# A change to a kernel

A Trainium2 kernel in raw Bass. Each change is traced through the code before it is run; then its result is given, and at the end why.

## The inputs

From the reference program:

~~~python
D_MODEL = 1024
BATCH = 1
SEQ = 256
DEPTH = 1
N_META = 16
SSD_EXPAND = 2
D_INNER = SSD_EXPAND * D_MODEL
SSD_HEADDIM = 64
SSD_HEADS = D_INNER // SSD_HEADDIM
SSD_GROUPS = 4
SSD_HPG = SSD_HEADS // SSD_GROUPS
D_STATE = 128
CONV_K = 4
CONV_DIM = D_INNER + 2 * SSD_GROUPS * D_STATE
CHUNK = 256
DT_MIN = 1e-3
DT_MAX = 1e-1
MLA_HEADS = 16
QK_NOPE = 64
QK_ROPE = 32
V_HEAD = 64
Q_LORA = 384
KV_LORA = 256
ROPE_THETA = 10000.0
Q_BLOCK = 128
N_EXPERTS = 32
TOP_K = 4
D_EXPERT = D_MODEL
SWIGLU_ALPHA = 1.702
SWIGLU_LIMIT = 7.0
MOE_BLOCK = 256
EPS = 1e-5
MLA_EPS = 1e-6
IN_SPLITS = [
    D_INNER,
    D_INNER + CONV_DIM,
    D_INNER + CONV_DIM + SSD_HEADS,
    D_INNER + CONV_DIM + SSD_HEADS + Q_LORA,
    D_INNER + CONV_DIM + SSD_HEADS + Q_LORA + KV_LORA + QK_ROPE,
]
IN_COLS = IN_SPLITS[-1] + 2 * D_MODEL
kernel_name = "meta_ssd_mla_gated_moe_block"
~~~

The reference program's inputs, by name, type and shape:

~~~text
x: float32 [1, 256, 1024]
meta_tokens: float32 [16, 1024]
norm_mix: float32 [1, 1024]
w_in: float32 [1, 1024, 7872]
conv_w: float32 [1, 4, 3072]
conv_b: float32 [1, 3072]
dt_bias: float32 [1, 32]
a_log: float32 [1, 32]
d_skip: float32 [1, 32]
ssd_norm: float32 [1, 2048]
w_ssd_out: float32 [1, 2048, 1024]
q_norm: float32 [1, 384]
w_uq: float32 [1, 384, 1536]
kv_norm: float32 [1, 256]
w_ukv: float32 [1, 256, 2048]
w_o: float32 [1, 1024, 1024]
w_out: float32 [1, 1024, 1024]
norm_ffn: float32 [1, 1024]
w_router: float32 [1, 1024, 32]
b_router: float32 [1, 32]
w_mlp1: float32 [1, 32, 1024, 2048]
b_mlp1: float32 [1, 32, 2048]
w_mlp2: float32 [1, 32, 1024, 1024]
b_mlp2: float32 [1, 32, 1024]
norm_final: float32 [1024]
~~~

## The kernel

This version passes the check below. Parts that the changes do not touch are left out, as marked.

~~~python
import concourse.bass as bass
from concourse import mybir
from contextlib import ExitStack
F32 = mybir.dt.float32
F32R = mybir.dt.float32r
I32 = mybir.dt.int32
ALU = mybir.AluOpType
ACT = mybir.ActivationFunctionType
AX = mybir.AxisListType
P = 128
D = 1024
KD = D // P
NMETA, SEQ = 16, 256
NB = 3
L = NMETA + SEQ
# ... lines 16 to 22 left out
MH = 16
NOPE, ROPE, VH = 64, 32, 64
QH = NOPE + ROPE
QL, KVL = 384, 256
KQ, KKV = QL // P, KVL // P
# ... lines 28 to 30 left out
SLOTS = 64
EPS, MLA_EPS = 1e-5, 1e-6
ALPHA, LIMIT = 1.702, 7.0
NEG = -1.0e30
# ... lines 35 to 44 left out
SLABS += [(f"so{i}", NX * 256) for i in range(4)] + [(f"wout{i}", KD * 512) for i in range(2)]
SLAB = {name: i for i, (name, _) in enumerate(SLABS)}
SLOT_OF = {"dkv": 0, "qa": 1, "B": 2, "C": 0, "uq0": 1, "uq1": 2, "ukv": 0, "xs0": 1, "xs1": 2, "xs2": 1, "xs3": 2, "z0": 1}
# ... lines 48 to 51 left out
NSLOT, SLOT = 6, 4096
PIECE = KD * P
NSPLIT = 3
UNIT = 4096
# ... lines 56 to 70 left out
def meta_ssd_mla_moe(nc, x, meta, slabs, vecs, rows, wts, b1, b2, out):
    ctx = ExitStack()
    with ctx:
        def sb(name, cols, dt=F32):
            return ctx.enter_context(nc.sbuf_tensor(name, [P, cols], dt))
        IN_WORK = NSLOT * SLOT
        overlays, end = {}, 0
# ... lines 78 to 84 stand in the diff
                    lent.enter_context(nc.sbuf_tensor(f"before_{name}", [P, at - end], F32))
                overlays[name] = lent.enter_context(nc.sbuf_tensor(name, [P, n], F32R))
                end = at + n
        ring = sb("ring", NSLOT * SLOT)
# ... lines 89 to 92 left out
        ones = sb("ones", P)
# ... lines 94 to 100 left out
        bank = [ctx.enter_context(nc.psum_tensor(f"bank{i}", [P, 512], F32)) for i in range(8)]
        def w(at, n):
            return work[:, at:at + n]
        def sm(at, n):
            return small[:, at:at + n]
# ... lines 106 to 108 left out
        hn_hi = overlays["hn_hi"][:, :].rearrange("p (k t) -> p k t", k=KD)
        hn_lo = overlays["hn_lo"][:, :].rearrange("p (k t) -> p k t", k=KD)
        AT_hi, head_row = overlays["AT_hi"], overlays["head_row"]
# ... lines 112 to 115 left out
        attn_hi = overlays["attn_hi"][:, :].rearrange("p (k t) -> p k t", k=KD)
        attn_lo = overlays["attn_lo"][:, :].rearrange("p (k t) -> p k t", k=KD)
        split = [overlays[f"split{i}"][:, :].rearrange("p (i k n) -> p i k n", i=2, k=KD) for i in range(NSPLIT)]
# ... lines 119 to 145 left out
        y2_lo = overlays["y2_lo"][:, :].rearrange("p (c t) -> p c t", c=NX)
        y2_hi = [overlays[f"y2_hi{i // 8}"][:, (i % 8) * SEQ:(i % 8 + 1) * SEQ] for i in range(NX)]
        xdt = w(R + 9216, 768).rearrange("p (i b t) -> p i b t", i=2, b=NB)
        ztanh = w(R + 9984, 512).rearrange("p (i t) -> p i t", i=2)
        zcopy = w(R + 10496, 512).rearrange("p (i t) -> p i t", i=2)
        ysq = w(R + 4096, 1024).rearrange("p (i t) -> p i t", i=4)
        zw = w(9216, 256)
# ... lines 153 to 158 stand in the diff
        xres = w(9216, 2048).rearrange("p (b d) -> p b d", b=2)
        h1 = xres
        xn = w(17920, 2048).rearrange("p (b d) -> p b d", b=2)
        xnT = w(4096, 2048).rearrange("p (b k t) -> p b k t", b=2, k=KD)
        hsq = w(3072, 1024).rearrange("p (i d) -> p i d", i=2)
        ex = w(R + 10752, 64).rearrange("p (b e) -> p b e", b=2)
        rest = w(R + 10816, 64).rearrange("p (b e) -> p b e", b=2)
        nf = w(6144, 1024)
# ... lines 167 to 188 left out
        ssx, ssk, ssq = sm(0, 3), sm(3, 3), sm(6, 2)
        rsx, rsk, rsq = sm(8, 3), sm(11, 3), sm(14, 2)
        dtv, dta, dt = sm(16, 96), sm(112, 96), sm(208, 96)
        dA, As = sm(304, 96), sm(400, 96)
        AT = sm(496, 256)
        negA = sm(752, 32)
        rmax, nmax = sm(784, 2), sm(786, 4).rearrange("p (i b) -> p i b", i=2)
        rsum = sm(790, 4).rearrange("p (i b) -> p i b", i=2)
        rinv = sm(794, 2)
        kr = w(R + 6912, 192).rearrange("p (i b r) -> p i b r", i=4, b=NB)
# ... lines 199 to 205 stand in the diff
        rsn = sm(564, 2)
        ssh4 = sm(560, 4).rearrange("p (b n) -> p b n", b=2)
        PW = sm(624, 132).rearrange("p (i e) -> p i e", i=4)
        ssh, rsh, cmax = sm(796, 2), sm(798, 2), sm(800, 1)
        nrt = sm(801, 3)
        rsxq = sm(804, 2)
        root2, ms2, eps_col, spare = sm(97, 2), sm(99, 2), sm(101, 1), sm(102, 1)
        def sem(name):
            return ctx.enter_context(nc.semaphore(name))
        vec_in, x_in = sem("vec_in"), [sem(f"x_in{b}") for b in range(NB)]
        slab_in = [sem(f"slab_in{i}") for i in range(3)]
        hn_hi_ready, hn_lo_ready, hi_ready, lo_ready = sem("hn_hi_ready"), sem("hn_lo_ready"), sem("hi_ready"), sem("lo_ready")
        so_half, attn_hi_ready, y2_hi_ready, y2_lo_ready = sem("so_half"), sem("attn_hi_ready"), sem("y2_hi_ready"), sem("y2_lo_ready")
        xres_in, rows_in, bias_in = sem("xres_in"), sem("rows_in"), sem("bias_in")
# ... lines 220 to 228 left out
        proj_done, proj_read = sem("proj_done"), sem("proj_read")
# ... lines 230 to 234 left out
        k_done, q_done, kT_ready, qT_ready = sem("k_done"), sem("q_done"), sem("kT_ready"), sem("qT_ready")
# ... lines 236 to 239 left out
        zw_ready = sem("zw_ready")
        diff2_ready, AT_hi_ready, AT_lo_ready = sem("diff2_ready"), sem("AT_hi_ready"), sem("AT_lo_ready")
        acum_done, diff_ready, decay_exp, sc_ready = sem("acum_done"), sem("diff_ready"), sem("decay_exp"), sem("sc_ready")
        xtr_done, xdt_ready = sem("xtr_done"), sem("xdt_ready")
# ... lines 244 to 249 stand in the diff
        xn_trans, xnT_ready = sem("xn_trans"), sem("xnT_ready")
        rsn_ready, mask_ready, w_trans = sem("rsn_ready"), sem("mask_ready"), sem("w_trans")
        logits_done, top_ready, top_exp, route_ready = sem("logits_done"), sem("top_ready"), sem("top_exp"), sem("route_ready")
        pos_done, wT_ready, count_ready = sem("pos_done"), sem("wT_ready"), sem("count_ready")
        moe_zero, moe_step = sem("moe_zero"), sem("moe_step")
# ... lines 255 to 264 left out
        UNITS = [("dkv", b) for b in ORDER] + [("qa", b) for b in (1, 2)]
        UNITS += [("cv", c) for c in range(8)] + [("q", i) for i in range(8)] + [("v", i) for i in range(6)]
        UNITS += [("cv", 8 + c) for c in range(NX)] + [("z", c) for c in range(NX)] + [("g", c) for c in range(16)]
        U = {key: u for u, key in enumerate(UNITS)}
        def slab(name):
            at = SLOT_OF[name] * SLOT
            return ring[:, at:at + SLABS[SLAB[name]][1]]
        def arrived(name):
            s = SLOT_OF[name]
            return slab_in[s], 16 * (NEIGHBOURS[s].index(name) + 1)
        PIECES = [(("B", "C", "xs0", "xs1", "xs2", "xs3")[c // 4], c % 4, (proj_done, U["cv", c] + 1)) for c in range(24)]
        PIECES += [(f"z{c // 4}", c % 4, (proj_done, U["z", c] + 1)) for c in range(NX)]
# ... lines 277 to 289 stand in the diff
        w1_odd = [w(at, UNIT) for at in ODD_AT]
# ... lines 291 to 297 stand in the diff
            n = 2 * (u // 3) + u % 3
            return (None, None) if u % 3 == 2 else (n // 4, n % 4)
        block = ctx.enter_context(nc.Block())
        @block.sync
        def _(sp):
# ... lines 303 to 309 left out
            def load_w1(e, u, odd):
                buf, arrival = (w1_odd, w1_odd_in) if odd else (w1_sb, w1_in)
                sp.dma_start(buf[u], unit_of(e, u)).then_inc(arrival[u], 16)
            def load_w2(e, c):
                sp.dma_start(w2_sb[c], unit_of(e, W1_UNITS + c)).then_inc(w2_in[c], 16)
            def load_extra(i):
                half = unit_of(1, W1_UNITS)[:, i * (UNIT // 2):(i + 1) * (UNIT // 2)]
                sp.dma_start(extra[i], half).then_inc(extra_in[i], 16)
            for i, (name, n) in enumerate(SLABS):
# ... lines 319 to 322 left out
                sp.dma_start(slab(name), slabs[:, OFF[i]:OFF[i] + n]).then_inc(slab_in[s], 16)
                if name == "g0":
                    load_w1(1, 0, True)
                elif name == "so2":
                    sp.wait_ge(proj_done, len(UNITS))
# ... lines 328 to 332 left out
                    load_w1(0, 0, False)
                    load_extra(0)
                elif name == "so3":
# ... lines 336 to 338 left out
                    for n in range(2):
                        sp.dma_start(nfin[n], rows[:, D + n * 512:D + (n + 1) * 512]).then_inc(rows_in, 16)
            TURN = 11
            def load_up(e, t, odd):
                for u in range(W1_UNITS):
# ... lines 344 to 347 left out
                    load_w1(e, u, odd)
            def load_down(e, t):
                sp.wait_ge(down_used, t)
                load_w2(e, 0)
                sp.wait_ge(down_done, t)
                load_w2(e, 1)
# ... lines 354 to 370 stand in the diff
            load_w1(1, 3, True)
            load_up(2, 2, 0)
            load_up(3, 3, 1)
# ... lines 374 to 412 left out
        def _(pool):
            steps = 0
            def link(ins):
                nonlocal steps
                steps += 1
                ins.then_inc(pool_step, 1)
                pool.wait_ge(pool_step, steps)
# ... lines 420 to 422 left out
            pool.memset(sm(0, 16), 0.0)
# ... lines 424 to 427 left out
            pool.tensor_tensor(ident2[:, :], ident[:, 0:E + 1], ident[:, E:2 * E + 1], ALU.add)
            link(pool.memset(ones[:, :], 1.0))
# ... lines 430 to 439 left out
            for c in range(NX):
                pool.wait_ge(proj_read, U["z", c] + 1)
                link(pool.tensor_scalar(ztanh[:, c % 2, :], ztanh[:, c % 2, :], 1.0, None, ALU.add))
# ... lines 443 to 445 left out
            pool.wait_ge(diff_ready, NX)
            pool.wait_ge(diff2_ready, NX)
            pool.memset(PW[:, :, :], -1.0).then_inc(moe_zero, 1)
# ... lines 449 to 462 stand in the diff
        def _(a):
            a.wait_ge(meta_zero, 1)
            for b in ORDER:
                n = BLOCKS[b][1]
                a.wait_ge(x_in[b], 16 if b else 32)
                a.activation(junk[0:n, b, :], xtok[0:n, b, :], ACT.Square, accum_out=ssx[0:n, b:b + 1]).then_inc(x_squared, 1)
            def unit(kind, i):
                u = U[kind, i]
                a.wait_ge(proj_done, u + 1)
                return bank[u % 2]
            def hn_hi_of(i):
                a.wait_ge(hnN_ready, i + 1)
                a.activation(hn_hi[:, 4 * i:4 * i + 4, :], hnN[:, 4 * i:4 * i + 4, :], ACT.Copy).then_inc(hn_hi_ready, 1)
            def hi_of(p):
                a.wait_ge(*arrived(PIECES[p][0]))
                if p >= NSPLIT:
                    a.wait_ge(*PIECES[p - NSPLIT][2])
                a.activation(split[p % NSPLIT][:, 0], piece(p), ACT.Copy).then_inc(hi_ready, 1)
            for i, b in enumerate(ORDER):
# ... lines 482 to 484 left out
                a.activation(junk2[0:n, b * KVL:(b + 1) * KVL], ps[0:n, HEADS_S:HEADS_S + KVL], ACT.Square,
                             scale=rsx[0:n, b:b + 1], accum_out=ssk[0:n, b:b + 1])
                a.activation(mid[0:n, b, :], ps[0:n, 0:DKV], ACT.Copy, scale=rsx[0:n, b:b + 1]).then_inc(proj_read, 1)
# ... lines 488 to 490 left out
            for p in range(NSPLIT):
                hi_of(p)
            a.wait_ge(rsxq_ready, 1)
            for b in range(2):
                ps = unit("qa", b + 1)
                a.activation(junk2[:, 768 + b * QL:768 + (b + 1) * QL], ps[:, 0:QL], ACT.Square,
                             scale=rsxq[:, b:b + 1], accum_out=ssq[:, b:b + 1])
                a.activation(qa[:, b, :], ps[:, 0:QL], ACT.Copy, scale=rsxq[:, b:b + 1]).then_inc(proj_read, 1)
            def conv_in(c):
# ... lines 500 to 509 left out
                a.activation(conv[:, c % 3, :], ps[:, 0:L], ACT.Identity, scale=v("conv_w", 4 * c + 3, 1),
                             bias=v("conv_b", c, 1)).then_inc(proj_read, 1)
# ... lines 512 to 523 left out
            a.activation(dt[:, :], dta[:, :], ACT.Exp, scale=-1.0).then_inc(act_step, 1)
            a.activation(negA[:, :], v("a_log"), ACT.Exp).then_inc(act_step, 1)
            a.wait_ge(act_step, 2)
            a.activation(dta[:, :], dt[:, :], ACT.Ln, bias=1.0).then_inc(dt_ln, 1)
            a.wait_ge(latent_trans, 1)
            a.activation(kTh[NOPE:P, 0, :], bank[7][NOPE:P, 0:L], ACT.Copy).then_inc(kpeT_ready, 1)
            a.activation(kTh[0:NOPE, 1, :], bank[7][0:NOPE, 0:L], ACT.Copy).then_inc(kpeT_ready, 1)
# ... lines 531 to 537 left out
            for i in range(8):
                ps = unit("q", i)
                b, part = i % 2, i // 2
                a.activation(q_sb[:, b, part * QL:(part + 1) * QL], ps[:, 0:QL], ACT.Copy,
                             scale=float(QH) ** -0.5).then_inc(proj_read, 1)
            a.wait_ge(cum_read, 1)
            a.activation(AT_hi[:, :], AT[:, :], ACT.Copy).then_inc(AT_hi_ready, 1)
            a.wait_ge(dA_ready, 1)
            for i in range(6):
                ps = unit("v", i)
                n = BLOCKS[i // 2][1]
                a.activation(V[0:n, i // 2, (i % 2) * 512:(i % 2 + 1) * 512], ps[0:n, :], ACT.Copy).then_inc(proj_read, 1)
                if i in (2, 4):
                    hi_of(8 + i // 2 - 1)
            def k_pair(i):
                a.wait_ge(k_done, i + 1)
                a.activation(kTh[0:NOPE, 0, :], bank[6][0:NOPE, 0:L], ACT.Copy).then_inc(kT_ready, 1)
                a.activation(kTh[NOPE:P, 1, :], bank[6][NOPE:P, 0:L], ACT.Copy).then_inc(kT_ready, 1)
            def exp_head(h):
                a.wait_ge(scores_read, h + 1)
                a.activation(probs[:, h % 2, 0, 0:L - P], probs[:, h % 2, 0, 0:L - P], ACT.Exp,
                             bias=nmax[:, h % 2, 0:1], accum_out=rsum[:, h % 2, 0:1])
                a.activation(probs[:, h % 2, 1, :], probs[:, h % 2, 1, :], ACT.Exp,
                             bias=nmax[:, h % 2, 1:2], accum_out=rsum[:, h % 2, 1:2]).then_inc(exp_done, 1)
            k_pair(0)
            exp_head(0)
            for h in range(MH):
# ... lines 565 to 570 left out
                if h and h % 2 == 0:
                    a.wait_ge(pv_done, h // 2)
                    a.activation(attn_hi[:, h // 2 - 1, :], bank[3][:, 0:SEQ], ACT.Copy).then_inc(attn_hi_ready, 1)
# ... lines 574 to 576 left out
                a.activation(pT[:, h % 2, 0:3 * P], bank[4][:, 0:3 * P], ACT.Copy).then_inc(pTa_ready, 1)
            tanh_of(8 + MH - 1)
            a.wait_ge(pv_done, KD)
            a.activation(attn_hi[:, KD - 1, :], bank[3][:, 0:SEQ], ACT.Copy).then_inc(attn_hi_ready, 1)
            def diff2_of(c):
# ... lines 582 to 584 left out
                for b, (lo, at) in enumerate(DECAY_AT):
                    col = b * HEADS_S + 2 * c + 1
                    last = a.activation(decay[:, c % 2, 1, at:at + SEQ - lo], bank[4][:, lo:SEQ], ACT.Relu,
                                        scale=-1.0, bias=As[:, col:col + 1])
                last.then_inc(diff2_ready, 1)
            def exp_decay(c):
# ... lines 591 to 593 left out
                a.activation(decay[:, c % 2, 1, :], decay[:, c % 2, 1, :], ACT.Exp, scale=-1.0).then_inc(decay_exp, 1)
            def squares_of(c):
# ... lines 596 to 598 left out
                a.activation(ysq[:, c % 4, :], y2T[:, c, :], ACT.Square, scale=0.5).then_inc(ysq_ready, 1)
            diff2_of(0)
            hi_of(PZ + 2)
            exp_decay(0)
            def z_of(c):
# ... lines 604 to 606 left out
                a.activation(ztanh[:, c % 2, :], ps[:, 0:SEQ], ACT.Tanh, scale=0.5)
                a.activation(zcopy[:, c % 2, :], ps[:, 0:SEQ], ACT.Copy).then_inc(proj_read, 1)
            z_of(0)
            for c in range(NX):
# ... lines 611 to 617 left out
                hi_of(PZ + c + 3)
            squares_of(NX - 1)
            for u in range(PSO - PG):
                if u:
                    hi_of(PG + u + 2)
                g, stage = norm_stage(u)
                if stage == 3:
                    a.wait_ge(yn_ready, CHUNKS_PER_GROUP * (g + 1))
                    for c in range(CHUNKS_PER_GROUP * g, CHUNKS_PER_GROUP * (g + 1)):
                        a.activation(y2_hi[c], y2T[:, c, :], ACT.Copy).then_inc(y2_hi_ready, 1)
# ... lines 628 to 662 stand in the diff
                a.activation(xg[:, :], bank[7][:, :], ACT.Copy).then_inc(xg_ready, 1)
            def gatheredT(n):
                a.wait_ge(xg_trans, n - 1)
                a.activation(xgT[:, :, :].rearrange("p j t -> p (j t)"), bank[7][:, :], ACT.Copy).then_inc(xgT_ready, 1)
            def expert_round(r):
                t0 = r * E
                def sig_of(t):
                    a.wait_ge(glu_ready, t + 1)
                    a.activation(act[:, :], glu[:, :], ACT.Tanh, scale=0.5 * ALPHA).then_inc(sig_ready, 1)
                def actT_of(t, actT=actT):
                    a.wait_ge(act_trans, t + 1)
                    a.activation(actT[:, :, :].rearrange("p j t -> p (j t)"), bank[7][:, :], ACT.Copy,
                                 scale=0.5).then_inc(actT_ready, 1)
                def ob_of(t, at=6):
                    a.wait_ge(down_done, t + 1)
                    a.activation(ob[:, :], bank[at][:, :], ACT.Copy).then_inc(ob_ready, 1)
                def step(t, gathers, routing):
                    actT_of(t)
                    if routing:
                        a.wait_ge(w_trans, 1)
                        a.activation(wTs[:, :], bank[7][:, 0:SEQ], ACT.Copy).then_inc(wT_ready, 1)
# ... lines 684 to 690 left out
                if r is FIRST:
                    for half, done, ready in ((0, low_gathered, xgT_low_ready), (1, gather_done, xgT_ready)):
                        cols = slice(half * SLOTS, (half + 1) * SLOTS)
                        a.wait_ge(done, 1)
                        a.activation(xgT[:, :, cols], bank[7 - half][:, 0:4 * SLOTS].rearrange("p (j t) -> p j t", j=4), ACT.Copy).then_inc(ready, 1)
# ... lines 696 to 708 left out
                a.activation(spare, ones[:, 0:1], ACT.Sqrt).then_inc(sqrt_loaded, 1)
# ... lines 710 to 717 left out
            for b, n in ((0, 0), (1, 0), (1, 1)):
                a.wait_ge(scattered, 2 * b + n + 1)
                a.activation(hsq_end[:, b, n * 512:(n + 1) * 512], bank[2 * b + n][:, :], ACT.Square,
                             accum_out=ssh4[:, b, n:n + 1]).then_inc(h2_squared, 1)
            a.wait_ge(eps_ready, 1)
            a.wait_ge(ssh_ready, 1)
            a.activation(root2, ssh[:, :], ACT.Sqrt, scale=1.0 / D, bias=eps_col).then_inc(ms_ready, 1)
            a.wait_ge(rsh_ready, 1)
            a.wait_ge(h2_scaled, 2)
            for n in range(2):
                half = slice(n * 512, (n + 1) * 512)
                a.activation(fin[:, 0, half], fin[:, 0, half], ACT.Copy, scale=rsh[:, 0:1]).then_inc(y0_ready, 1)
# ... lines 730 to 733 left out
        def _(d):
            steps = 0
            def link(ins):
                nonlocal steps
                steps += 1
                ins.then_inc(dve_step, 1)
                d.wait_ge(dve_step, steps)
# ... lines 741 to 759 left out
            def rsqrt_col(y, half, done):
                tmp = nrt[0:y.shape[0], 0:1]
                yi = y.bitcast(I32)
                link(d.tensor_scalar(yi, half.bitcast(I32), 1, None, ALU.logical_shift_right))
                link(d.tensor_scalar(yi, yi, -1.0, -554214945.0, ALU.mult, ALU.add))
                for i in range(3):
                    link(d.scalar_tensor_tensor(tmp, y, half, y, ALU.mult, ALU.mult))
                    last = d.scalar_tensor_tensor(y, tmp, -1.5, y, ALU.add, ALU.mult)
                    if i < 2:
                        link(last)
                last.then_inc(done, 1)
# ... lines 771 to 773 left out
            def rstd(dst, src, n, eps, done=None):
                cols = src.shape[1]
# ... lines 776 to 797 left out
            for i in range(2):
                d.wait_ge(hn_hi_ready, i + 1)
                d.tensor_tensor(hn_lo[:, 4 * i:4 * i + 4, :], hnN[:, 4 * i:4 * i + 4, :], hn_hi[:, 4 * i:4 * i + 4, :],
                                ALU.subtract).then_inc(hn_lo_ready, 1)
            def lo_of(p):
                d.wait_ge(hi_ready, p + 1)
                d.tensor_tensor(split[p % NSPLIT][:, 1], piece(p), split[p % NSPLIT][:, 0], ALU.subtract).then_inc(lo_ready, 1)
# ... lines 805 to 830 left out
            def conv_of(c):
                d.wait_ge(proj_read, U["cv", c] + 1)
# ... lines 833 to 835 left out
                d.scalar_tensor_tensor(dst, src[:, 2:2 + L], v("conv_w", 4 * c + 2, 1), dst, ALU.mult,
                                       ALU.add).then_inc(conv_done, 1)
# ... lines 838 to 889 left out
            d.wait_ge(proj_read, U["q", 7] + 1)
# ... lines 891 to 910 left out
            def max_head(h):
# ... lines 912 to 914 left out
                d.tensor_tensor_reduce(out=probs[:, h % 2, 0, 0:L - P], in0=bank[2][:, 0:L - P], in1=keymask[:, P:L],
                                       scale=1.0, scalar=NEG, op0=ALU.add, op1=ALU.max, accum_out=rmax[:, 0:1])
                link(d.tensor_tensor_reduce(out=probs[:, h % 2, 1, :], in0=bank[2][:, L - P:2 * L - P], in1=keymask[:, :],
                                            scale=1.0, scalar=NEG, op0=ALU.add, op1=ALU.max, accum_out=rmax[:, 1:2]))
# ... lines 919 to 925 left out
            def attn_lo_of(i):
                d.wait_ge(attn_hi_ready, i + 1)
                d.tensor_tensor(attn_lo[:, i, :], bank[3][:, 0:SEQ], attn_hi[:, i, :], ALU.subtract).then_inc(pv_read, 1)
# ... lines 929 to 968 left out
            def var_group(g):
                d.wait_ge(gsum_done, CHUNKS_PER_GROUP // 2 * (g + 1))
                d.tensor_scalar(var_g[:, g * SEQ:(g + 1) * SEQ], bank[7][:, 0:SEQ], 1.0 / 512, EPS, ALU.mult,
                                ALU.add).then_inc(gsum_read, 1)
            def ysum_of(c):
                d.wait_ge(ysq_ready, c + 1)
                d.tensor_tensor(ysq[:, c % 4 - 1, :], ysq[:, c % 4 - 1, :], ysq[:, c % 4, :], ALU.add).then_inc(ysum_ready, 1)
# ... lines 976 to 979 left out
            for c in range(NX):
# ... lines 981 to 990 left out
                d.scalar_tensor_tensor(yv, xT[:, c, NMETA:L], v("d_skip", c, 1), bank[3 + 2 * (c % 2)][:, 0:SEQ], ALU.mult,
                                       ALU.add).then_inc(ssdy_read, 1)
# ... lines 993 to 1000 left out
            def merge_attention(m):
# ... lines 1002 to 1004 left out
                d.scalar_tensor_tensor(mT[:, m, :], gt[:, KD + m, :], 1.0, bank[2 + m % 2][:, 0:SEQ], ALU.add,
                                       ALU.mult).then_inc(merged, 1)
            for u in range(PSO - PG):
                lo_of(PG + u + 2)
# ... lines 1009 to 1012 left out
                if stage is not None:
                    val, rs, tmp = (t[:, g * SEQ:(g + 1) * SEQ] for t in (var_g, rstd_g, tmp_g))
                if stage == 0:
                    d.wait_ge(gsum_read, g + 1)
                    rsqrt_guess(rs, val)
                    newton(rs, val, tmp)
                elif stage == 1:
                    newton(rs, val, tmp)
                    newton(rs, val, tmp)
                elif stage == 2:
# ... lines 1023 to 1027 left out
            for m in range(KD):
                for p in (PSO + 2 * m + 2, PSO + 2 * m + 3):
                    if p < len(PIECES):
                        lo_of(p)
# ... lines 1032 to 1061 stand in the diff
                link(d.scalar_tensor_tensor(lg[:, b, :], bank[4 + b][:, 0:E], rsh[:, b:b + 1], v("b_router"), ALU.mult, ALU.add))
                link(d.max(mx8[:, b, :], lg[:, b, :]))
                link(d.memset(mx8[:, b, TOPK:8], -NEG))
                link(d.match_replace(out=rest[:, b, :], in_to_replace=mx8[:, b, :], in_values=lg[:, b, :], imm_value=NEG))
                d.tensor_scalar(mask[:, b, :], rest[:, b, :], NEG, None, ALU.is_equal).then_inc(mask_ready, 1)
                d.tensor_scalar(nm4[:, b:b + 1], mx8[:, b, 0:1], -1.0, None, ALU.mult).then_inc(top_ready, 1)
            def weights(b):
                d.wait_ge(top_exp, b + 1)
                d.wait_ge(mask_ready, b + 1)
                link(d.tensor_tensor(ex[:, b, :], ex[:, b, :], mask[:, b, :], ALU.mult))
# ... lines 1072 to 1087 stand in the diff
            ps = bank[6][:, 0:2 * E].rearrange("p (b e) -> p b e", b=2)
            link(d.tensor_tensor(pos[:, :, :], ps, mask[:, :, :], ALU.mult))
            def first_pick():
                for b in range(2):
                    last = d.tensor_scalar(hot[:, b, :], iota_slot1[:, :], pos[:, b, 0:1], rsh[:, b:b + 1], ALU.is_equal, ALU.mult)
                last.then_inc(hot_ready, 1)
                link(d.tensor_scalar(PW[:, 0:2, 0:E], pos[:, :, :], -1.0, None, ALU.add))
            def routing():
# ... lines 1096 to 1103 stand in the diff
            FIRST_ROUND = 1 + (E - 2) * LINKS + 2 * (LINKS - 1)
            PER_ROUND = FIRST_ROUND + 2
            def expert_round(r, first):
                t0 = r * E
                def link_at(n):
                    def link(ins):
                        nonlocal n
                        n = n + 1
                        ins.then_inc(moe_step, 1)
                        d.wait_ge(moe_step, n)
# ... lines 1114 to 1126 left out
                def swiglu(t, e, link, more):
# ... lines 1128 to 1135 left out
                    link(d.scalar_tensor_tensor(lin[:, :], lin[:, :], 1.0, glu[:, :], ALU.add, ALU.mult))
                    d.wait_ge(sig_ready, t + 1)
                    d.scalar_tensor_tensor(act[:, :], act[:, :], 1.0, lin[:, :], ALU.add, ALU.mult).then_inc(act_ready, 1)
# ... lines 1139 to 1178 left out
            with d.If(cm > SLOTS):
                with d.Fori(1, SEQ // SLOTS) as r:
                    d.tensor_scalar(PW[:, 0:2, 0:E], PW[:, 0:2, 0:E], -float(SLOTS), None, ALU.add).then_inc(moe_step, 1)
# ... lines 1182 to 1184 left out
            d.wait_ge(rows_in, 48)
# ... lines 1186 to 1188 left out
            d.tensor_tensor_reduce(out=hsq_end[:, 0, 512:D], in0=h2_copy, in1=bank[1][:, :], scale=1.0, scalar=0.0,
                                   op0=ALU.mult, op1=ALU.add, accum_out=ssh4[:, 0, 1:2]).then_inc(h2_dve_squared, 1)
# ... lines 1191 to 1194 left out
            d.tensor_tensor(ssh[:, :], ssh4[:, :, 0], ssh4[:, :, 1], ALU.add).then_inc(ssh_ready, 1)
# ... lines 1196 to 1198 left out
            y, tmp = rsh[:, :], nrt[:, 0:2]
# ... lines 1200 to 1202 left out
            d.scalar_tensor_tensor(y, tmp, 1.5, y, ALU.add, ALU.mult).then_inc(rsh_ready, 1)
# ... lines 1204 to 1207 left out
        def _(pe):
            def mm(o, lhsT, rhs, start=True, stop=True):
                return pe.matmul(o, lhsT, rhs, start=start, stop=stop)
            def take(name):
                pe.wait_ge(*arrived(name))
                return slab(name)
            def split_mm(o, p, hi, lo, start, stop):
                pe.wait_ge(lo_ready, p + 1)
                ws = split[p % NSPLIT]
# ... lines 1217 to 1235 left out
            for i, b in enumerate(ORDER):
# ... lines 1237 to 1243 left out
                last.then_inc(proj_done, 1)
                if i == 1:
# ... lines 1246 to 1249 left out
                    mm(bank[7][:, 0:2], shifted[0:NMETA, 0:P], rsx[0:NMETA, 1:3], False, True).then_inc(rsx_spread, 1)
            wsl = take("qa").rearrange("p (k n) -> p k n", k=KD)
            for b in (1, 2):
# ... lines 1253 to 1255 left out
                last.then_inc(proj_done, 1)
            def feature_unit(kind, i, p, t0):
                ps = unit(kind, i)
                split_mm(ps[:, 0:L - t0], p, lambda k: hn_hi[:, k, t0:L], lambda k: hn_lo[:, k, t0:L], True,
                         True).then_inc(proj_done, 1)
# ... lines 1261 to 1297 left out
            for half in range(2):
                wsl = take(f"uq{half}").rearrange("p (k n) -> p k n", k=KQ)
                for i in range(4 * half, 4 * half + 4):
                    b, part = i % 2, (i // 2) % 2
# ... lines 1302 to 1305 left out
                    last.then_inc(proj_done, 1)
                    if i == 2:
                        chunk_products()
            ukv = take("ukv").rearrange("p (k n) -> p k n", k=KKV)
            for i in range(6):
# ... lines 1311 to 1315 left out
                last.then_inc(proj_done, 1)
            def k_pair(i):
# ... lines 1318 to 1321 left out
                last.then_inc(k_done, 1)
# ... lines 1323 to 1329 left out
            def scores_head(h):
# ... lines 1331 to 1335 left out
                mm(bank[2][:, L - P:2 * L - P], qTh[:, h % 2, P:SEQ], kTh[:, h % 2, :]).then_inc(scores_done, 1)
# ... lines 1337 to 1377 left out
            def acum_of(c):
# ... lines 1379 to 1381 left out
                for j in range(2):
                    half = slice(j * 2 * E, (j + 1) * 2 * E)
# ... lines 1384 to 1392 left out
            def gsum_of(i):
# ... lines 1394 to 1396 left out
                mm(bank[7][:, 0:SEQ], ones[:, :], ysq[:, i % 2 * 2, :], i % 2 == 0, i % 2 == 1).then_inc(gsum_done, 1)
            pe.wait_ge(AT_lo_ready, 1)
            pe.wait_ge(scores_read, MH)
            pe.wait_ge(pTa_ready, MH)
            acum_of(0)
            pe.wait_ge(kT_ready, MH)
            pe.wait_ge(conv_fin, 24)
            xtr_of(0)
            for c in range(NX):
# ... lines 1406 to 1419 left out
                for b, ((_, n), (lo, at)) in enumerate(zip(BLOCKS, DECAY_AT)):
                    for j in range(2):
                        last = mm(bank[3 + 2 * (c % 2)][j * VH:(j + 1) * VH, lo:SEQ], xdt[0:n, c % 2, b, j * VH:(j + 1) * VH],
                                  decay[0:n, c % 2, j, at:at + SEQ - lo], b == 0, b == NB - 1)
# ... lines 1424 to 1431 left out
            for m in range(KD):
                if m >= 2:
                    pe.wait_ge(merged, m - 1)
                split_mm(bank[2 + m % 2][:, 0:SEQ], PWO + m, lambda k: attn_hi[:, k, :], lambda k: attn_lo[:, k, :], True,
                         True).then_inc(out_done, 1)
            pe.wait_ge(y2_lo_ready, KD)
            for m in range(KD):
                pe.wait_ge(merged, KD + m - 1)
                o = bank[2 + m % 2][:, 0:SEQ]
                split_mm(o, PSO + 2 * m, lambda k: y2_hi[k], lambda k: y2_lo[:, k, :], True, False).then_inc(so_half, 1)
                if m == 0:
                    pe.wait_ge(y2_lo_ready, NX)
# ... lines 1444 to 1460 stand in the diff
                last.then_inc(xn_trans, 1)
# ... lines 1462 to 1490 stand in the diff
            pe.wait_ge(mask_ready, 2)
            mm(bank[6][:, E:2 * E], tri[:, 0:P], mask[:, 1, :], False, True).then_inc(pos_done, 1)
            keep_h1(1, 1).then_inc(h1_kept, 1)
# ... lines 1494 to 1499 left out
            def down_bias():
                pe.wait_ge(wT_ready, 1)
                pe.wait_ge(bias_in, 64)
                for b in range(2):
                    for n in range(2):
                        rows = slice(SLOTS + n * E, SLOTS + (n + 1) * E)
                        mm(bank[2 * b + n][:, :], wTs[rows, b * P:(b + 1) * P], b2all[rows, :], False, False)
            def gather(t):
                pe.wait_ge(hot_ready, t + 1)
                for b in range(2):
                    for j in range(2):
                        last = mm(bank[7][j * SLOTS:(j + 1) * SLOTS, :], hot[:, b, :], xn[:, b, j * 512:(j + 1) * 512], b == 0, b == 1)
                last.then_inc(gather_done, 1)
            def gather_first():
                pe.wait_ge(hot_ready, 1)
                for half, done in ((0, low_gathered), (1, gather_done)):
                    for j in range(4):
                        k = 4 * half + j
                        for b in range(2):
                            last = mm(bank[7 - half][:, j * SLOTS:(j + 1) * SLOTS], xn[:, b, k * P:(k + 1) * P], hot[:, b, :], b == 0, b == 1)
                    last.then_inc(done, 1)
            def counts():
                mm(bank[6][:, SEQ:SEQ + E], ones[:, :], mask[:, 0, :], True, False)
                mm(bank[6][:, SEQ:SEQ + E], ones[:, :], mask[:, 1, :], False, True).then_inc(pos_done, 1)
# ... lines 1524 to 1540 left out
            def scatter_last(t):
                pe.wait_ge(ob_ready, t + 1)
                for b in range(2):
                    for n in range(2):
                        rows = slice(n * SLOTS, (n + 1) * SLOTS)
                        mm(bank[2 * b + n][:, :], scat_last[rows, b * P:(b + 1) * P], ob[rows, :], False, True).then_inc(scattered, 1)
# ... lines 1547 to 1557 left out
            def up(t, pair, odd, between, first=False, later=False):
# ... lines 1559 to 1562 left out
                weights, arrival = (w1_odd, w1_odd_in) if odd else (w1_sb, w1_in)
# ... lines 1564 to 1679 left out
            pe.wait_ge(xn_ready, 4)
# ... lines 1681 to 1710 left out
def pack_vectors(inp):
    import numpy as np
    def cols(a):
# ... lines 1714 to 1718 left out
    blocks = {
# ... lines 1720 to 1730 left out
        blocks[name] = np.broadcast_to(inp[name][0][None, :], (P, E))
# ... lines 1732 to 1750 left out
~~~

## The check

Each version is built for the chip and then run in the instruction-level simulator with its race detector on. The run must end, and the outputs must be finite and agree with the reference within bounds. A version can fail by a data race, a semaphore race, a deadlock, NaN or inf, wrong values, a read of memory that it has not written, or a refusal by the build. The simulator fills memory that was never written with NaN and refuses most reads of bytes that still belong to an earlier tile. The race detector takes semaphore waits and drains, with what follows from them, as order. Queue order serves between TensorE's matmuls and transposes, except in the row-tile case below; on another engine it does not order a compute instruction's write after an earlier compute instruction's read, whatever the distance. It also counts as data races, when nothing orders them, two engines on one PSUM bank and 32-partition quadrant, reads included; two matmuls from different row tiles of one tiling mode into one bank and quadrant; and two Pool instructions in which different Q7 cores both read or both write the same 16 partitions, the cores being counted from each operand's start partition. A wait on an engine's compute instruction covers its earlier compute instructions. Most reads of SBUF or PSUM bytes last written under another tensor's name are refused, padding included.

## Change 1, to the kernel above

~~~diff
--- before.py
+++ after.py
@@ -78,7 +78,7 @@
         with ExitStack() as lent:
             for name, at, n in [("hn_lo", 3 * SLOT, KD * L), ("AT_hi", 3 * SLOT + 3072, SEQ),
                                 ("head_row", 3 * SLOT + 3072 + 2 * SEQ, HEADS_S), ("split0", 4 * SLOT, 2 * PIECE), ("split1", 4 * SLOT + 2 * PIECE, 2 * PIECE),
-                                ("attn_lo", 5 * SLOT, KD * SEQ), ("split2", 5 * SLOT + 2048, 2 * PIECE), ("hn_hi", IN_WORK, KD * L),
+                                ("attn_lo", 5 * SLOT, KD * SEQ), ("split2", 5 * SLOT + 2048, 2 * PIECE), ("hn_hi", IN_WORK, KD * L), ("mT_lo", IN_WORK + 7168, KD * SEQ),
                                 ("attn_hi", IN_WORK + 11776, KD * SEQ), ("y2_lo", IN_WORK + 13824, NX * SEQ),
                                 ("y2_hi0", IN_WORK + 17920, KD * SEQ), ("y2_hi1", IN_WORK + 22528, KD * SEQ)]:
                 if at > end:
@@ -153,6 +153,8 @@
         yv = w(9472, 256)
         var_g = w(9728, GROUPS * 256)
         rstd_g, tmp_g = w(R + 6656, GROUPS * 256), w(R + 7680, GROUPS * 256)
+        mT_hi = attn_hi
+        mT_lo = overlays["mT_lo"][:, :].rearrange("p (k t) -> p k t", k=KD)
         gt = w(3072, 4096).rearrange("p (c t) -> p c t", c=16)
         mT = w(7168, 2048).rearrange("p (k t) -> p k t", k=KD)
         mtmp = w(11264, 512).rearrange("p (i t) -> p i t", i=2)
@@ -199,7 +201,7 @@
         wTs = sm(208, 256)
         lg = sm(16, 64).rearrange("p (b e) -> p b e", b=2)
         mx8 = sm(80, 16).rearrange("p (b e) -> p b e", b=2)
-        root = sm(96, 1)
+        root = [sm(103, 1), sm(96, 1)]
         pos = sm(128, 64).rearrange("p (b e) -> p b e", b=2)
         nm4, s4, r4 = sm(120, 2), sm(122, 2), sm(124, 2)
         mask = sm(496, 64).rearrange("p (b e) -> p b e", b=2)
@@ -244,6 +246,7 @@
         ssdy_done, ssdy_read, y2_ready, ysq_ready = sem("ssdy_done"), sem("ssdy_read"), sem("y2_ready"), sem("ysq_ready")
         ysum_ready, gsum_done, gsum_read, yn_ready = sem("ysum_ready"), sem("gsum_done"), sem("gsum_read"), sem("yn_ready")
         out_done, merged = sem("out_done"), sem("merged")
+        wout_used, mT_hi_ready, mT_lo_ready = sem("wout_used"), sem("mT_hi_ready"), sem("mT_lo_ready")
         wout_done, h1_ready, h1_squared, xn_ready = sem("wout_done"), sem("h1_ready"), sem("h1_squared"), sem("xn_ready")
         h1_kept, wr_ready = sem("h1_kept"), sem("wr_ready")
         half_ready, low_gathered, xgT_low_ready, root_ready, root_table = sem("half_ready"), sem("low_gathered"), sem("xgT_low_ready"), sem("root_ready"), sem("root_table")
@@ -277,13 +280,17 @@
         PIECES += [(f"g{c // 4}", c % 4, (proj_done, U["g", c] + 1)) for c in range(16)]
         PIECES += [(f"wo{m // 4}", m % 4, (out_done, m + 1)) for m in range(KD)]
         PIECES += [(f"so{m // 2}", 2 * (m % 2) + h, (out_done, KD + m + 1) if h else (so_half, m + 1)) for m in range(KD) for h in range(2)]
+        PIECES += [(f"wout{n}", q, (wout_done, 2) if (n, q) == (0, 3) else (wout_used, 3 * n + q + 1)) for n in range(2) for q in range(4)]
         PZ, PG = 24, 24 + NX
         PWO = PG + 16
         PSO = PWO + KD
+        POUT = PSO + 2 * KD
         def piece(p):
             name, part, _ = PIECES[p]
             if p < PSO:
                 return slab(name).rearrange("p (k n) -> p k n", k=KD)[:, :, part * P:(part + 1) * P]
+            if p >= POUT:
+                return slab(name)[:, part * PIECE:(part + 1) * PIECE].rearrange("p (k n) -> p k n", k=KD)
             j, h = part // 2, part % 2
             return slab(name).rearrange("p (k n) -> p k n", k=NX)[:, h * KD:(h + 1) * KD, j * P:(j + 1) * P]
         w1_sb = [ring[:, s * SLOT:s * SLOT + UNIT] for s in W1_SLOT]
@@ -291,7 +298,7 @@
         w2_sb = [ring[:, s * SLOT:s * SLOT + UNIT] for s in W2_SLOT]
         extra = [w(at, UNIT // 2) for at in EXTRA_AT]
         used = {"dkv": (proj_done, U["dkv", ORDER[-1]] + 1), "qa": (proj_done, U["qa", 2] + 1), "uq0": (proj_done, U["q", 3] + 1),
-                "uq1": (proj_done, U["q", 7] + 1), "ukv": (k_done, MH // 2), "wout0": (wout_done, 3), "wout1": (wout_done, 4)}
+                "uq1": (proj_done, U["q", 7] + 1), "ukv": (k_done, MH // 2)}
         for p, (name, _, _) in enumerate(PIECES):
             used[name] = (lo_ready, p + 1)
         def norm_stage(u):
@@ -354,17 +361,18 @@
             sp.wait_ge(*used["so3"])
             load_w1(0, 3, False)
             sp.wait_ge(out_done, 2 * KD)
-            load_w1(0, 1, False)
-            load_w1(0, 2, False)
+            load_w1(1, 1, True)
+            load_w1(1, 2, True)
             sp.wait_ge(merged, 2 * KD)
             sp.dma_start(nf, rows[:, 0:D]).then_inc(rows_in, 16)
-            load_w1(1, 1, True)
-            load_w1(1, 2, True)
-            load_extra(1)
             sp.wait_ge(*used["wout0"])
             load_w2(0, 0)
             sp.wait_ge(*used["wout1"])
             load_w2(0, 1)
+            sp.wait_ge(wout_done, 4)
+            load_w1(0, 1, False)
+            load_w1(0, 2, False)
+            load_extra(1)
             sp.wait_ge(xn_ready, 4)
             sp.wait_ge(h1_squared, 4)
             sp.wait_ge(h1_kept, 1)
@@ -449,14 +457,14 @@
             for c in range(NX):
                 pool.wait_ge(y2_hi_ready, c + 1)
                 pool.tensor_tensor(y2_lo[:, c, :], y2T[:, c, :], y2_hi[c], ALU.subtract).then_inc(y2_lo_ready, 1)
-            pool.wait_ge(merged, 2 * KD)
+            pool.wait_ge(rows_in, 48)
+            for n in range(2):
+                for b in range(2):
+                    half = slice(n * 512, (n + 1) * 512)
+                    pool.wait_ge(h1_ready, 2 * n + b + 1)
+                    pool.tensor_tensor(xn[:, b, half], h1[:, b, half], nf[:, half], ALU.mult).then_inc(xn_ready, 1)
+            pool.wait_ge(wout_done, 4)
             pool.memset(wpad[:, :, :], 0.0).then_inc(moe_zero, 1)
-            pool.wait_ge(rows_in, 48)
-            for b in range(2):
-                for n in range(2):
-                    half = slice(n * 512, (n + 1) * 512)
-                    pool.wait_ge(h1_ready, 2 * b + n + 1)
-                    pool.tensor_tensor(xn[:, b, half], h1[:, b, half], nf[:, half], ALU.mult).then_inc(xn_ready, 1)
             pool.wait_ge(h2_copied, 1)
             pool.tensor_tensor(fin[:, 0, 512:D], h2_copy, nfin[1][:, :], ALU.mult).then_inc(h2_scaled, 1)
         @block.scalar
@@ -628,35 +636,45 @@
                 if u < 16:
                     ps = unit("g", u)
                     a.activation(gt[:, u, :], ps[:, 0:SEQ], ACT.Tanh, scale=0.5).then_inc(proj_read, 1)
-            for p in range(PSO + 2, len(PIECES)):
-                hi_of(p)
+            for m in range(KD):
+                for p in (PSO + 2 * m + 2, PSO + 2 * m + 3):
+                    hi_of(p)
+                a.wait_ge(merged, KD + m + 1)
+                a.activation(mT_hi[:, m, :], mT[:, m, :], ACT.Copy).then_inc(mT_hi_ready, 1)
             def square_half(b, n):
-                a.wait_ge(h1_ready, 2 * b + n + 1)
-                if b:
-                    a.wait_ge(h1_squared, 2 * b + n - 1)
-                a.activation(hsq[:, n, :], h1[:, b, n * 512:(n + 1) * 512], ACT.Square,
+                i = 2 * n + b
+                a.wait_ge(h1_ready, i + 1)
+                if n:
+                    a.wait_ge(h1_squared, i - 1)
+                a.activation(hsq[:, b, :], h1[:, b, n * 512:(n + 1) * 512], ACT.Square,
                              accum_out=ssh4[:, b, n:n + 1]).then_inc(h1_squared, 1)
             def xn_copy(b, n):
-                a.wait_ge(xn_trans, 2 * b + n + 1)
+                a.wait_ge(xn_trans, 2 * n + b + 1)
                 a.activation(xnT[:, b, 4 * n:4 * n + 4, :].rearrange("p k t -> p (k t)"), bank[2 * b + n][:, :],
                              ACT.Copy).then_inc(xnT_ready, 1)
+            def root_of(b):
+                a.wait_ge(root_table, 1)
+                a.wait_ge(h1_squared, b + 3)
+                a.wait_ge(half_ready, b + 1)
+                a.activation(root[b], ssh4[:, b, 1:2], ACT.Sqrt, scale=1.0 / D, bias=ssh[:, b:b + 1]).then_inc(root_ready, 1)
             def top_weights(b):
                 a.wait_ge(top_ready, b + 1)
                 a.activation(ex[:, b, :], lg[:, b, :], ACT.Exp, bias=nm4[:, b:b + 1]).then_inc(top_exp, 1)
+            for q in range(2, 7):
+                hi_of(POUT + q)
             square_half(0, 0)
+            square_half(1, 0)
+            hi_of(POUT + 7)
+            xn_copy(0, 0)
+            a.activation(root[0], ones[:, 0:1], ACT.Sqrt).then_inc(root_table, 1)
+            xn_copy(1, 0)
             square_half(0, 1)
-            xn_copy(0, 0)
-            square_half(1, 0)
+            root_of(0)
             xn_copy(0, 1)
-            xn_copy(1, 0)
+            square_half(1, 1)
+            root_of(1)
+            xn_copy(1, 1)
             top_weights(0)
-            a.activation(root, ones[:, 0:1], ACT.Sqrt).then_inc(root_table, 1)
-            square_half(1, 1)
-            a.wait_ge(root_table, 1)
-            a.wait_ge(h1_squared, 4)
-            a.wait_ge(half_ready, 2)
-            a.activation(root, ssh4[:, 1, 1:2], ACT.Sqrt, scale=1.0 / D, bias=ssh[:, 1:2]).then_inc(root_ready, 1)
-            xn_copy(1, 1)
             top_weights(1)
             def gathered(n):
                 a.wait_ge(gather_done, n)
@@ -1032,30 +1050,27 @@
                 d.wait_ge(out_done, KD + m + 1)
                 link(d.scalar_tensor_tensor(mtmp[:, m % 2, :], gt[:, m, :], 1.0, bank[2 + m % 2][:, 0:SEQ], ALU.add, ALU.mult))
                 d.tensor_tensor(mT[:, m, :], mT[:, m, :], mtmp[:, m % 2, :], ALU.add).then_inc(merged, 1)
+                d.wait_ge(mT_hi_ready, m + 1)
+                d.tensor_tensor(mT_lo[:, m, :], mT[:, m, :], mT_hi[:, m, :], ALU.subtract).then_inc(mT_lo_ready, 1)
             d.wait_ge(xres_in, 32)
             def residual_half(b, n):
-                d.wait_ge(wout_done, 2 * b + n + 1)
+                d.wait_ge(wout_done, 2 * n + b + 1)
                 half = slice(n * 512, (n + 1) * 512)
                 d.scalar_tensor_tensor(h1[:, b, half], bank[4 + 2 * n + b][:, :], 0.5, xres[:, b, half], ALU.mult,
                                        ALU.add).then_inc(h1_ready, 1)
             def first_half(b):
-                d.wait_ge(h1_squared, 2 * b + 1)
+                d.wait_ge(h1_squared, b + 1)
                 d.tensor_scalar(ssh[:, b:b + 1], ssh4[:, b, 0:1], 1.0 / D, EPS, ALU.mult, ALU.add).then_inc(half_ready, 1)
             def rstd_block(b):
-                d.wait_ge(h1_squared, 2 * (b + 1))
+                d.wait_ge(h1_squared, b + 3)
                 d.wait_ge(half_ready, b + 1)
                 y, tmp = rsh[:, b:b + 1], nrt[:, 0:1]
-                if b:
-                    d.wait_ge(root_ready, 1)
+                d.wait_ge(root_ready, b + 1)
                 link(d.scalar_tensor_tensor(ssh[:, b:b + 1], ssh4[:, b, 1:2], 1.0 / D, ssh[:, b:b + 1], ALU.mult, ALU.add))
-                if b:
-                    link(d.reciprocal(y, root))
-                    link(d.scalar_tensor_tensor(tmp, y, ssh[:, b:b + 1], y, ALU.mult, ALU.mult))
-                    link(d.tensor_scalar(tmp, tmp, -0.5, 1.5, ALU.mult, ALU.add))
-                    d.tensor_tensor(y, tmp, y, ALU.mult).then_inc(rsn_ready, 1)
-                else:
-                    link(d.tensor_scalar(ssh[:, b:b + 1], ssh[:, b:b + 1], 0.5, None, ALU.mult))
-                    rsqrt_col(y, ssh[:, b:b + 1], rsn_ready)
+                link(d.reciprocal(y, root[b]))
+                link(d.scalar_tensor_tensor(tmp, y, ssh[:, b:b + 1], y, ALU.mult, ALU.mult))
+                link(d.tensor_scalar(tmp, tmp, -0.5, 1.5, ALU.mult, ALU.add))
+                d.tensor_tensor(y, tmp, y, ALU.mult).then_inc(rsn_ready, 1)
             def top4(b):
                 d.wait_ge(logits_done, b + 1)
                 d.wait_ge(rsn_ready, b + 1)
@@ -1072,16 +1087,18 @@
                 link(d.tensor_reduce(s4[:, b:b + 1], ex[:, b, :], AX.X, ALU.add))
                 link(d.reciprocal(r4[:, b:b + 1], s4[:, b:b + 1]))
                 link(d.tensor_scalar(PW[:, 2 + b, 0:E], ex[:, b, :], r4[:, b:b + 1], None, ALU.mult))
+            for q in range(2, 6):
+                lo_of(POUT + q)
             residual_half(0, 0)
+            residual_half(1, 0)
+            lo_of(POUT + 6)
+            first_half(0)
+            first_half(1)
+            lo_of(POUT + 7)
             residual_half(0, 1)
-            first_half(0)
             rstd_block(0)
-            residual_half(1, 0)
+            residual_half(1, 1)
             top4(0)
-            d.wait_ge(moe_zero, 1)
-            weights(0)
-            first_half(1)
-            residual_half(1, 1)
             rstd_block(1)
             top4(1)
             d.wait_ge(pos_done, 1)
@@ -1096,8 +1113,9 @@
                 d.wait_ge(pos_done, 2)
                 link(d.tensor_reduce(cmax[:, :], bank[6][:, SEQ:SEQ + E], AX.X, ALU.max))
                 d.tensor_copy(cmax_i[:, :], cmax[:, :]).then_inc(count_ready, 1)
+                d.wait_ge(moe_zero, 2)
+                weights(0)
                 weights(1)
-                d.wait_ge(moe_zero, 2)
                 d.tensor_copy(wpad[:, :, SLOTS:P].rearrange("p b (n e) -> p b n e", n=2),
                               PW[:, 2:4, 0:E].unsqueeze(2).to_broadcast([P, 2, 2, E])).then_inc(route_ready, 1)
             LINKS = 3
@@ -1444,17 +1462,25 @@
                 split_mm(o, PSO + 2 * m + 1, lambda k: y2_hi[KD + k], lambda k: y2_lo[:, KD + k, :], False,
                          True).then_inc(out_done, 1)
             pe.wait_ge(gsum_read, GROUPS)
-            wout = [take(f"wout{n}").rearrange("p (k n) -> p k n", k=KD) for n in range(2)]
-            def wout_unit(b, n, ks):
-                for k in ks:
-                    if (b, n) == (0, 0) and k >= KD - 2:
-                        pe.wait_ge(merged, KD + k + 1)
-                    elif (b, n, k) == (0, 0, 0):
-                        pe.wait_ge(merged, 2 * KD - 2)
-                    last = mm(bank[4 + 2 * n + b][:, :], mT[:, k, b * P:(b + 1) * P], wout[n][:, k, :], k == 0, k == KD - 1)
+            def wout_piece(n, q, blocks):
+                p = POUT + 4 * n + q
+                pe.wait_ge(lo_ready, p + 1)
+                ws = overlays[f"split{p % NSPLIT}"]
+                for kk in range(2):
+                    k = 2 * q + kk
+                    if n == 0:
+                        pe.wait_ge(mT_lo_ready, k + 1)
+                    hi, lo = ws[:, kk * 512:(kk + 1) * 512], ws[:, PIECE + kk * 512:PIECE + (kk + 1) * 512]
+                    for b in blocks:
+                        o, cols = bank[4 + 2 * n + b][:, :], slice(b * P, (b + 1) * P)
+                        mm(o, mT_hi[:, k, cols], hi, k == 0, False)
+                        mm(o, mT_hi[:, k, cols], lo, False, False)
+                        last = mm(o, mT_lo[:, k, cols], hi, False, k == KD - 1)
+                        if k == KD - 1:
+                            last.then_inc(wout_done, 1)
                 return last
             def h1_transposes(b, n):
-                pe.wait_ge(h1_ready, 2 * b + n + 1)
+                pe.wait_ge(h1_ready, 2 * n + b + 1)
                 for k in range(4):
                     last = pe.transpose(bank[2 * b + n][:, k * P:(k + 1) * P],
                                         h1[:, b, (4 * n + k) * P:(4 * n + k + 1) * P], ident[:, :])
@@ -1462,29 +1488,34 @@
             def logits(b, n):
                 if b == 0 and n == 0:
                     pe.wait_ge(wr_ready, 1)
-                pe.wait_ge(xnT_ready, 2 * b + n + 1)
+                pe.wait_ge(xnT_ready, 2 * n + b + 1)
                 for k in range(4 * n, 4 * n + 4):
                     last = mm(bank[4 + b][:, 0:E], xnT[:, b, k, :], v("w_router", k * E, E), k == 0, k == KD - 1)
                 if n:
                     last.then_inc(logits_done, 1)
-            wout_unit(0, 0, range(KD)).then_inc(wout_done, 1)
-            wout_unit(0, 1, range(KD)).then_inc(wout_done, 1)
+            for q in range(3):
+                wout_piece(0, q, (0, 1)).then_inc(wout_used, 1)
+            wout_piece(0, 3, (0, 1))
+            wout_piece(1, 0, (0, 1)).then_inc(wout_used, 1)
             h1_transposes(0, 0)
-            wout_unit(1, 0, range(KD)).then_inc(wout_done, 1)
+            wout_piece(1, 1, (0,))
+            wout_piece(1, 2, (0,))
+            h1_transposes(1, 0)
+            wout_piece(1, 3, (0,))
+            logits(0, 0)
+            wout_piece(1, 1, (1,))
+            logits(1, 0)
+            wout_piece(1, 2, (1,))
             h1_transposes(0, 1)
-            wout_unit(1, 1, range(0, 3))
-            logits(0, 0)
-            logits(0, 1)
-            h1_transposes(1, 0)
-            wout_unit(1, 1, range(3, KD)).then_inc(wout_done, 1)
-            logits(1, 0)
-            h1_transposes(1, 1)
+            wout_piece(1, 3, (1,))
             def keep_h1(b, n):
                 return mm(bank[2 * b + n][:, :], ident[:, :], h1[:, b, n * 512:(n + 1) * 512], True, False)
+            logits(0, 1)
             keep_h1(0, 0)
+            h1_transposes(1, 1)
+            keep_h1(1, 0)
             logits(1, 1)
             keep_h1(0, 1)
-            keep_h1(1, 0)
             pe.wait_ge(mask_ready, 1)
             mm(bank[6][:, 0:E], tri[:, 0:P], mask[:, 0, :])
             mm(bank[6][:, E:2 * E], ones[:, :], mask[:, 0, :], True, False)
~~~

### Trace

**Step 1. The hunks.**
- Overlays: adds `mT_lo` (F32R, 2048 columns) at `IN_WORK + 7168`.
- Views: `mT_hi = attn_hi`, plus a 3-D view of `mT_lo`.
- `root` becomes two columns, `sm(103)` and `sm(96)`.
- Semaphores: `wout_used`, `mT_hi_ready`, `mT_lo_ready`.
- `PIECES` gains eight wout pieces, with `POUT`; `used["wout*"]` becomes `lo_ready`.
- SP: odd loads 1 and 2 move earlier; `load_w1(0,1)`, `load_w1(0,2)` and `load_extra(1)` move after `wout_done` 4.
- Pool: xn runs n-major; the `wpad` memset moves after `wout_done` 4.
- ACT: splits `mT`, reorders squares, copies and roots.
- DVE: writes `mT_lo`, indexes n-major, moves `weights(0)` into `routing`.
- PE: three-product `wout_piece`, new order, banks 4 to 7 and 0 to 3.

**Step 2. Overlay geometry.** `hn_hi` ends at 8*272 = 2176, `mT_lo` spans 7168 to 9216, and `attn_hi` starts at 11776. The list stays ascending, so padding is positive. The offsets of the other views point to `work` starting at `IN_WORK`, so `mT_lo` lies exactly on `mT = w(7168, 2048)`. Is the subtraction then harmful? It reads `mT[m]` and writes the same elements in place, element for element. ACT's read of `mT[m]` is closed by `d.wait_ge(mT_hi_ready, m + 1)`. No printed line reads `mT[m]` afterwards, so the change of name refuses nothing. PE then reads under `mT_lo`.

**Step 3. `mT_hi` over `attn_hi`.** ACT writes chunk m after `merged >= KD+m+1`. For m=0 that follows `out_done` 9, after all eight attention products in PE's queue. `attn_lo_of` also reads `attn_hi`, but it is an earlier DVE operation, covered by `merged`. PE reads `mT_hi[k]` after `mT_lo_ready >= k+1`, which follows `mT_hi_ready`. For n=1 the n=0 waits have already passed.

Could a weight load land in 11776 to 13824 meanwhile? `load_extra(1)` now follows `wout_done` 4. `EXTRA_AT` and `ODD_AT` are left out and remain unresolved.

**Step 4. Split indices.** The ACT and DVE loops reach `PSO+2m+3`; at m=7 that is PSO+17 = POUT+1. Pieces 2 to 7 follow, none twice. Reuse: POUT+2 waits for `out_done` 16; POUT+3, +4, +5 wait for `wout_used` 1, 2, 3; POUT+6 waits for `wout_done` 2; POUT+7 waits for `wout_used` 4. PE supplies used counts 1, 2, 3 from n=0 and 4 from (1,0). Targets above 4 are never awaited. Pieces (1,1) to (1,3) stay in three different slots for both block passes.

A piece is slab columns q*1024 to (q+1)*1024, or k=2q and 2q+1 at 512 columns each; `hi` and `lo` at kk*512 and PIECE+kk*512 match. ACT's `arrived` wait covers the slab, and DVE inherits it through `hi_ready`. All six operand slices are F32R.

**Step 5. Matmul groups.** Each bank starts once at k=0 with mT_hi*hi and stops at k=7 with mT_lo*hi. Banks 4, 5, 6, 7 hold separate groups, so no start clears another's bits. `wout_done` becomes 1 and 2 from piece (0,3), then 3 and 4. DVE asks for 2n+b+1 in the order (0,0), (1,0), (0,1), (1,1), which agrees. The same index serves `h1_ready`, `xn_trans` and `xnT_ready`, and each producer uses that order.

**Step 6. Can the engines block?** Loop m: ACT's second split needs `so_half` m+1, which PE can give from pieces split one trip earlier. DVE then gets `out_done`, raises `merged`, ACT answers with `mT_hi_ready`. This holds for m=0, 4 and 7.

Tail: POUT+6 is split by ACT before any square. DVE does `residual_half(0,0)`, `residual_half(1,0)`, then its low part, while PE passes `h1_transposes(0,0)` and piece (1,1). ACT squares both blocks, then splits POUT+7; `first_half(1)` needs only those squares. Piece (1,3,0) gives `wout_done` 3. `logits(0,0)` needs `xnT_ready` 1, supplied after POUT+7. `root_of(0)` has square 3 and `half_ready` 1. `xn_copy(0,1)` has `xn_trans` 3, given before `logits(0,1)` waits for it. `xn_copy(1,1)` precedes `top_weights(0)`, so `logits(1,1)` does not depend on `top4`. No cycle appears. SP's `wout_done` 4 comes after the wout slab loads.

**Step 7. PSUM readers.** `logits(0,0)` overwrites bank 4 after `xnT_ready` 1, hence after `h1_ready` 1 and DVE's read of bank 4; `logits(1,0)` has `h1_ready` 2 behind it. `keep_h1(0,0)` on bank 0 follows `xnT_ready` 3; `keep_h1(1,0)` on bank 2 needs 2; `keep_h1(0,1)` on bank 1 follows 4. The mask products on bank 6 follow `residual_half(0,1)` through `mask_ready`. The Trainium skill's PSUM page treats two engines on one bank and quadrant as a collision; these waits keep them apart.

**Step 8. Removed `moe_zero` wait.** `first_pick` writes PW after Pool's PW memset, and the earlier wait is gone. Is the pair unordered? Pool's later `y2_lo` increments are awaited by PE (`y2_lo_ready, NX`) before `out_done`, and DVE waits for `out_done`. A wait on a Pool instruction covers its earlier memset, so this is ordered. `weights(0)` and `weights(1)` now follow `moe_zero` 2, as does the `wpad` copy.

**Step 9. Small columns and squares.** `sm(103)` lies between `spare` at 102 and `nm4` at 120; it overlies only the old `dtv`. The dummy Sqrt fills `root[0]`, and `root_table` orders the real write. `hsq[:, b]` is rewritten after `h1_squared` 1 or 2, which are the matching first halves. DVE updates `ssh` after `root_ready` b+1, closing ACT's bias read. `nrt` is reused after `top4(0)` waited for `rsn_ready` 1. Both blocks use the Newton formula that block 1 had.

**Step 10. Loads and Pool.** `nf` overwrites gt chunks after `merged` 16, and `rows_in` 48 covers all three loads. `load_w2` waits for the last `lo_ready` of each wout slab, covering both split reads. The loads now behind `wout_done` 4 come after the last split and `mT` reads. Pool's xn overwrites `y2_hi0` after `h1_ready`, past all so products. Odd loads 1 and 2 need only `out_done` 16; whether that suffices depends on the hidden `ODD_AT`.

**Step 11. Forecast.** No fault follows from the printed lines. The riskiest access is the in-place `mT_lo` write over `mT`, closed by `d.wait_ge(mT_hi_ready, m + 1)`. The remaining doubt is the hidden load addresses against `mT_hi` and gt. The three-product split should keep the values close. A pass is expected.

Verdict before the run: it passes the check (chance of passing: 77 in 100).

### Result

The version passed the check. It also gave the right result on a Trainium2 chip.

## Why change 1 passed

A near version deadlocked:

~~~text
DeadlockException: Deadlock detected!
simulate(): machine quiescent with 28 timeline(s) still parked — deadlock:
  core 0 I-131: parked on SemWait { wait: SyncWait { sync_type: semaphore, id: 110, ant_name: Some("lo_ready"), wait_mode: sem_ge_imm, wait_value: Some(88), wait_reg: None }, receive_overhead_ns: 0 }
  core 0 I-1768: parked on SemWait { wait: SyncWait { sync_type: semaphore, id: 196, ant_name: Some("wout_used"), wait_mode: sem_ge_imm, wait_value: Some(5), wait_reg: None }, receive_overhead_ns: 8 }
[cut]
~~~

From that version to this one:

~~~diff
--- before.py
+++ after.py
@@ -281,5 +281,5 @@
         PIECES += [(f"wo{m // 4}", m % 4, (out_done, m + 1)) for m in range(KD)]
         PIECES += [(f"so{m // 2}", 2 * (m % 2) + h, (out_done, KD + m + 1) if h else (so_half, m + 1)) for m in range(KD) for h in range(2)]
-        PIECES += [(f"wout{n}", q, (wout_done, 2) if (n, q) == (0, 3) else (wout_used, 4 * n + q + 1)) for n in range(2) for q in range(4)]
+        PIECES += [(f"wout{n}", q, (wout_done, 2) if (n, q) == (0, 3) else (wout_used, 3 * n + q + 1)) for n in range(2) for q in range(4)]
         PZ, PG = 24, 24 + NX
         PWO = PG + 16
~~~

The easiest place to break is the recycling of the three split buffers across the eight wout pieces. `hi_of` makes piece p wait for the release of piece p - 3. POUT is 80, so POUT+7 is piece 87 and must wait for the release of POUT+4, which is wout piece (1,0).

PE increments `wout_used` four times only: three times in `for q in range(3)`, and once at `wout_piece(1, 0, (0, 1)).then_inc(wout_used, 1)`. Piece (0,3) is released by `wout_done` 2 instead, so it adds no count. The formula `3 * n + q + 1` therefore gives (1,0) the target 4, which PE reaches before it needs piece 87.

The near version used `4 * n + q + 1`, so the same release became `wout_used` 5, one more than PE ever gives. The message shows I-1768 parked on exactly that value, likely ACT's `hi_of(POUT + 7)`. With piece 87 never split, `lo_ready` stops at 87. I-131, parked on 88, is likely PE's wait in `wout_piece` for piece (1,3) or the loader's wait through `used["wout1"]`; the message does not say which.

The deciding rule comes from the code: a wait target must not exceed the increments that can precede it. The targets 5, 6 and 7 of the last three pieces are harmless because no piece follows to wait on them.

The trace in hindsight. The forecast was right. Step 4 decided it: it ran the reuse targets, took `wout_used` 4 for POUT+7, and counted three increments from n=0 plus one from (1,0), which is exactly where the near version fails. Step 6 then followed the tail through ACT's split of POUT+7 and found no cycle.



Step 2 inferred the start of `work` from matching offsets. Steps 3 and 10 left the hidden load addresses (`EXTRA_AT`, `ODD_AT`) open. The passing check found no race or wrong value from those loads in its run; the separate chip result was also right. The near version on a chip was not run.

To carry over. When buffer releases in a ring move to a counting semaphore and one of them is signalled by a different semaphore, count the increments actually issued before each awaited target, since the skipped one shifts every later target by one.
